# A change to a kernel

A Trainium2 kernel in Tile. Each change is traced through the code before it is run; then its result is given, and at the end why.

## The inputs

From the reference program:

~~~python
D_MODEL = 1024
BATCH = 1
SEQ = 512
DEPTH = 2
N_MIXERS = 2
NORM_EPS = 1e-6
GDN_K_HEADS = 8
GDN_V_HEADS = 16
GDN_HEAD_K = 128
GDN_HEAD_V = 128
GDN_CONV = 4
GDN_CHUNK = 64
GDN_QK = GDN_K_HEADS * GDN_HEAD_K
GDN_V = GDN_V_HEADS * GDN_HEAD_V
GDN_CONV_DIM = 2 * GDN_QK + GDN_V
GDN_PROJ = GDN_CONV_DIM + GDN_V + 2 * GDN_V_HEADS
SC_WIDTH = 2 * D_MODEL
SC_CONV = 3
SC_PROJ = 4 * SC_WIDTH
N_GDN_LAYERS = (DEPTH + 1) // 2
N_SC_LAYERS = DEPTH // 2
kernel_name = "hybrid_gdn_shortconv_sandwich"
_drawn_inputs = setup_inputs
def setup_inputs(seed: int = 0) -> dict:
    key = jax.random.key(seed)
    ks = jax.random.split(key, 12)
    f32 = jnp.float32
    x = jax.random.normal(ks[0], (BATCH, SEQ, D_MODEL), f32)
    pre_norm_w = 1.0 + 0.05 * jax.random.normal(ks[1], (DEPTH, D_MODEL), f32)
    post_norm_w = 1.0 + 0.05 * jax.random.normal(ks[2], (DEPTH, D_MODEL), f32)
    gdn_w_in = jax.random.normal(ks[3], (N_GDN_LAYERS, D_MODEL, GDN_PROJ), f32) * D_MODEL ** -0.5
    gdn_conv_w = jax.random.normal(ks[4], (N_GDN_LAYERS, GDN_CONV, GDN_CONV_DIM), f32) * GDN_CONV ** -0.5
    gdn_A_log = jnp.log(jax.random.uniform(ks[5], (N_GDN_LAYERS, GDN_V_HEADS), f32, 1.0, 16.0))
    dt = jnp.exp(jax.random.uniform(ks[6], (N_GDN_LAYERS, GDN_V_HEADS), f32,
                                    float(np.log(1e-3)), float(np.log(1e-1))))
    gdn_dt_bias = dt + jnp.log(-jnp.expm1(-dt))
    gdn_norm_w = 1.0 + 0.05 * jax.random.normal(ks[7], (N_GDN_LAYERS, GDN_HEAD_V), f32)
    gdn_w_out = jax.random.normal(ks[8], (N_GDN_LAYERS, GDN_V, D_MODEL), f32) * GDN_V ** -0.5
    sc_w_in = jax.random.normal(ks[9], (N_SC_LAYERS, D_MODEL, SC_PROJ), f32) * D_MODEL ** -0.5
    sc_conv_w = jax.random.normal(ks[10], (N_SC_LAYERS, SC_CONV, SC_WIDTH), f32) * SC_CONV ** -0.5
    sc_w_out = jax.random.normal(ks[11], (N_SC_LAYERS, SC_WIDTH, D_MODEL), f32) * SC_WIDTH ** -0.5
    return {"x": x, "pre_norm_w": pre_norm_w, "post_norm_w": post_norm_w,
            "gdn_w_in": gdn_w_in, "gdn_conv_w": gdn_conv_w, "gdn_A_log": gdn_A_log,
            "gdn_dt_bias": gdn_dt_bias, "gdn_norm_w": gdn_norm_w, "gdn_w_out": gdn_w_out,
            "sc_w_in": sc_w_in, "sc_conv_w": sc_conv_w, "sc_w_out": sc_w_out}
def setup_inputs(seed=0):
    import zlib
    import numpy as np
    out = dict(_drawn_inputs(seed))
    spreads = {}
    factors = {}
    for name, (base, spread) in spreads.items():
        noise = np.random.default_rng([zlib.crc32(name.encode()), seed]).standard_normal(out[name].shape)
        drawn = base * np.exp(spread * noise) if base else spread * noise
        out[name] = __import__('jax').numpy.asarray(drawn.astype(out[name].dtype))
    for name, factor in factors.items():
        out[name] = (out[name] * factor).astype(out[name].dtype)
    return out
~~~

## The kernel

This version passes the check below. Parts that the changes do not touch are left out, as marked.

~~~python
from contextlib import ExitStack, contextmanager
import numpy as np
import concourse.bass as bass
import concourse.tile as tile
from concourse import mybir
from concourse.masks import make_identity
from concourse._compat import with_exitstack
F32 = mybir.dt.float32
F32R = mybir.dt.float32r
I32 = mybir.dt.int32
AF = mybir.ActivationFunctionType
ALU = mybir.AluOpType
PSUM = bass.MemoryType.PSUM
DRAM = bass.MemoryType.DRAM
P = 128
T = 512
H = T // 2
D = 1024
KD = D // P
NH = 16
NKH = 8
NC = T // P
QK = NKH * P
VW = NH * P
EPS = 1e-6
SCW = 2048
NSC = SCW // P
C_PRE0, C_CONV = 0, 8
C_SCC = C_CONV + 128
C_NW = C_SCC + 48
NCOLS = C_NW + 1
TC = dict(schedule_with_timeline_sim=True)
BASE = 1000000
MM = 0.217
ADJ = {
# ... lines 36 to 49 left out
class Pump:
    def __init__(self, tc):
        self.tc, self.now, self.chains = tc, 0.0, []
    def prio(self, off):
        self.tc.cur_priority = BASE + int((self.now + off) * 100)
    def add(self, chain, off=-10):
        code = chain.gi_code
        args = [chain.gi_frame.f_locals[n] for n in code.co_varnames[:code.co_argcount]]
        name = code.co_name + "".join(
            str(getattr(a, "g", a)) for a in args if isinstance(a, int) or hasattr(a, "g"))
        self.chains.append([self.now, chain, off, name, 0])
        self._step(self.chains[-1])
    def _step(self, item):
        keep = self.tc.cur_priority
        self.prio(item[2])
        try:
            d = next(item[1])
            if isinstance(d, tuple):
                item[4] += 1
                d = max(0.0, d[0] + ADJ.get("%s:%d" % (item[3], item[4]), 0.0))
            item[0] = self.now + d
        except StopIteration:
            self.chains.remove(item)
        self.tc.cur_priority = keep
    def run(self):
        for item in sorted(self.chains, key=lambda c: c[0]):
            if item in self.chains and item[0] <= self.now:
                self._step(item)
    def pe(self, us, run=True):
        self.now += us
        if run:
            self.run()
    def idle(self):
        self.now = max(self.now + 0.1, min(c[0] for c in self.chains))
        self.run()
@with_exitstack
def trunk_kernel(ctx, tc, xT, x, cols, rows, eye, post0, pre1, post1, w_in, w_out, sw_in, sw_out, out):
# ... lines 87 to 89 left out
    w_in_v = w_in.rearrange("(k p) n -> p k n", p=P)
    w_out_v = w_out.rearrange("(k p) n -> p k n", p=P)
# ... lines 92 to 94 left out
    cst = ctx.enter_context(tc.tile_pool(name="cst", bufs=1))
    dram = ctx.enter_context(tc.tile_pool(name="dram", bufs=1, space=DRAM))
    wp = ctx.enter_context(tc.tile_pool(name="wp", bufs=2))
    ps_p = ctx.enter_context(tc.tile_pool(name="ps_p", bufs=2, space=PSUM))
    ps_d = ctx.enter_context(tc.tile_pool(name="ps_d", bufs=4, space=PSUM))
    ps_o = ctx.enter_context(tc.tile_pool(name="ps_o", bufs=2, space=PSUM))
    ident = cst.tile([P, P], F32, name="ident")
    make_identity(nc, ident)
    ones = cst.tile([P, P], F32, name="ones")
    nc.vector.memset(ones, 1.0)
    utri = cst.tile([P, P], F32, name="utri")
    nc.gpsimd.affine_select(out=utri, in_=ones, pattern=[[1, P]], compare_op=ALU.is_ge,
                            fill=0.0, base=0, channel_multiplier=-1)
    ltri = cst.tile([P, P], F32, name="ltri")
    nc.gpsimd.affine_select(out=ltri, in_=ones, pattern=[[-1, P]], compare_op=ALU.is_ge,
                            fill=0.0, base=-1, channel_multiplier=1)
    col = cst.tile([P, NCOLS], F32, name="col")
    nc.scalar.dma_start(out=col, in_=cols)
    rowp = cst.tile([P, 32], F32, name="rowp")
    def ccol(i):
        return col[:, i:i + 1]
    @contextmanager
    def at(off):
        keep = tc.cur_priority
        pump.prio(off)
        yield
        tc.cur_priority = keep
    def after(ins, other, sync=False):
        kind = mybir.DependencyClass.Sync if sync else mybir.DependencyClass.NoSync
        tc.add_manual_dep(ins.ins, other.ins.name, mybir.DependencyInfo(kind, mybir.DependencyReason.DATA),
                          reason="order of activation tables")
    def pd(shape, name):
        return ps_d.tile(shape, F32, tag="pd", name=name)
    def split(dst_hi, dst_lo, src, pool_lo=False, dve_hi=False):
        if dve_hi:
            nc.vector.tensor_copy(dst_hi, src)
        else:
            nc.scalar.copy(dst_hi, src)
        eng = nc.gpsimd if pool_lo else nc.vector
        eng.tensor_tensor(out=dst_lo, in0=src, in1=dst_hi.bitcast(F32), op=ALU.subtract)
    def weights(src, pool_lo=False, dve_hi=False, store=None):
        _, kk, n = src.shape
        raw = wp.tile([P, kk, n], F32, tag="wraw", name="wraw", bufs=3)
        nc.sync.dma_start(out=raw, in_=src)
        hi, lo = store or (wp.tile([P, kk, n], F32R, tag="w" + t, name="w" + t) for t in ("hi", "lo"))
        split(hi, lo, raw, pool_lo=pool_lo, dve_hi=dve_hi)
        return hi, lo
    def mm3(ps, lh, ll, rh, rl, start, stop):
        nc.tensor.matmul(ps, lhsT=lh, rhs=rh, start=start, stop=False)
        nc.tensor.matmul(ps, lhsT=lh, rhs=rl, start=False, stop=False)
        nc.tensor.matmul(ps, lhsT=ll, rhs=rh, start=False, stop=stop)
    def unit(src, rhs, t=slice(0, T), pool_lo=False, dve_hi=False):
        K, m, n = len(rhs), src.shape[2], t.stop - t.start
        with at(-16):
            hi, lo = weights(src, pool_lo, dve_hi)
        ps = ps_p.tile([P, n], F32, tag="pp", name="pp")
        for k in range(K):
            mm3(ps[:m], hi[:, k], lo[:, k], rhs[k][0][:, t], rhs[k][1][:, t], k == 0, k == K - 1)
            pump.pe(3 * MM * n / T)
        return ps
    def rsqrt(pool, y, shape, tag, eng=None):
        r = pool.tile(shape, F32, tag=tag + "r", name=tag + "r")
        t = pool.tile(shape, F32, tag=tag + "t", name=tag + "t")
        nc.vector.tensor_scalar(out=r.bitcast(I32), in0=y.bitcast(I32), scalar1=-0.5, scalar2=float(0x5f3759df),
                                op0=ALU.mult, op1=ALU.add)
        eng = eng or nc.gpsimd
        for _ in range(3):
            eng.tensor_tensor(out=t, in0=r, in1=r, op=ALU.mult)
            eng.tensor_tensor(out=t, in0=t, in1=y, op=ALU.mult)
            eng.tensor_scalar(out=t, in0=t, scalar1=-0.5, scalar2=1.5, op0=ALU.mult, op1=ALU.add)
            eng.tensor_tensor(out=r, in0=r, in1=t, op=ALU.mult)
        return r
    og_d = dram.tile([2, 3, P, 4, T], F32, name="og_d")
    gt_d = dram.tile([2, NH, T], F32, name="gt_d")
    dt_d = dram.tile([NH, P, NC, P], F32, name="dt_d")
    gt = ctx.enter_context(tc.tile_pool(name="gt", bufs=1))
    hp = ctx.enter_context(tc.tile_pool(name="hp", bufs=1))
    es = ctx.enter_context(tc.tile_pool(name="es", bufs=2))
    sm = ctx.enter_context(tc.tile_pool(name="sm", bufs=2))
    hh, hl = (hp.tile([P, 8, T], F32R, name=n) for n in ("hh", "hl"))
    hT = [(hh[:, k], hl[:, k]) for k in range(KD)]
    NVB = 4
    beta, nG, neG, edec, eGl = (gt.tile([P, NH, NC], F32, name=n) for n in ("beta", "nG", "neG", "edec", "eGl"))
    class G:
        def __init__(self, g):
            self.g = g
            self.kT, self.qT, self.ktok, self.nv, self.qkd, self.qg = {}, {}, {}, {}, [], []
            self.nq, self.est, self.nz, self.solved, self.done, self.ngate = 0, 0, 0, False, False, 0
            self.xdone = False
    groups = [G(g) for g in range(4)]
    tc_pe = ctx.enter_context(tc.manual_schedule(engines={mybir.EngineType.PE}))
    with ExitStack() as L0:
        dl = L0.enter_context(tc.tile_pool(name="dl", bufs=2))
        def wide(name):
            ts = [es.tile([P, n, T], F32, tag=t, name=name + t, bufs=1) for n, t in ((4, "Na"), (2, "Nb"), (2, "X"))]
            return [t[:, i] for t in ts for i in range(t.shape[1])]
        xt = [es.tile([P, 4, T], F32, tag="Na", name="xtNa", bufs=1), es.tile([P, 2, T], F32, tag="Nb", name="xtNb", bufs=1)]
        xt = [t[:, i] for t in xt for i in range(t.shape[1])]
        xt += [dl.tile([P, T], F32, tag="ktok", name="xtk", bufs=4) for _ in range(2)]
        sq = [dl.tile([P, 4, T], F32, tag="E", name="sqx", bufs=3) for _ in range(2)]
        sq = [sq[k // 4][:, k % 4] for k in range(KD)]
        xh = [dl.tile([P, 4, T], F32R, tag="zT", name="xh") for _ in range(2)]
        xl = [(dl, "nv", NVB)] * 4 + [(es, "qkd", 4)] * 4
        xop = [(xh[k // 4][:, k % 4], xl[k][0].tile([P, T], F32R, tag=xl[k][1], name="xl", bufs=xl[k][2]))
               for k in range(KD)]
        def start_w(src, load=True):
            raw = wp.tile([P, KD, src.shape[2]], F32, tag="wraw", name="wraw", bufs=3)
            if load:
                nc.sync.dma_start(out=raw, in_=src)
            return raw
        def start_split(raw, hi_eng, lo_eng, store=None, ks=slice(0, KD)):
            hi, lo = store or [wp.tile(list(raw.shape), F32R, tag="w" + n, name="w" + n) for n in ("hi", "lo")]
            (nc.scalar.copy if hi_eng is nc.scalar else hi_eng.tensor_copy)(hi[:, ks], raw[:, ks])
            lo_eng.tensor_tensor(out=lo[:, ks], in0=raw[:, ks], in1=hi[:, ks].bitcast(F32), op=ALU.subtract)
            return hi, lo
        warm = sm.tile([P, 1], F32, tag="warm", name="warm", bufs=1)
# ... lines 211 to 225 left out
        wm = ps_o.tile([P, P], F32, tag="po", name="wm")
        for _ in range(14):
            nc.tensor.matmul(wm, lhsT=ones, rhs=ones, start=True, stop=True)
        def square(k, eng):
            if eng is nc.scalar:
                nc.scalar.activation(sq[k], xt[k], AF.Square)
            else:
                eng.tensor_tensor(out=sq[k], in0=xt[k], in1=xt[k], op=ALU.mult)
        def xadd(a, b, eng):
            eng.tensor_tensor(out=sq[a], in0=sq[a], in1=sq[b], op=ALU.add)
        gate_w = [es.tile([P, KD, 32], F32R, tag="acc", name="wg") for _ in range(2)]
        w_1 = [wp.tile([P, KD, P], F32R, tag="w" + n, name="w" + n) for n in ("hi", "lo")]
# ... lines 238 to 254 left out
        psb, ps1 = (ps_p.tile([P, T], F32, tag="pp", name="pp" + n) for n in "b1")
# ... lines 256 to 258 left out
        ba = es.tile([32, T], F32, tag="vT", name="ba")
# ... lines 260 to 262 left out
        def sums():
            for c in range(NC):
                nc.tensor.matmul(ss[:, c:c + 1], lhsT=sq[KD - 1][:, c * P:(c + 1) * P], rhs=ones[:, 0:1],
                                 start=True, stop=True)
            nc.vector.tensor_scalar(out=rx, in0=ss, scalar1=1.0 / D, scalar2=EPS, op0=ALU.mult, op1=ALU.add)
            nc.scalar.activation(rx, rx, AF.Sqrt)
            nc.vector.reciprocal(rx, rx)
            nc.scalar.activation(na, rowp[:, 16:32], AF.Exp)
            nc.vector.tensor_scalar_mul(na, na, -1.0)
        bcs = dl.tile([P, T], F32, tag="S", name="bcs")
        rx = sm.tile([P, NC], F32, tag="rx", name="rx", bufs=1)
        na = sm.tile([P, NH], F32, tag="na", name="na", bufs=1)
        y, m, t, u, r = (sm.tile([P, NH, NC], F32, tag="gs" + n, name="gs" + n, bufs=1) for n in "ymtur")
        g = sm.tile([P, NH, NC], F32, tag="gg", name="gg", bufs=1)
        gr = dl.tile([NH, 2, T], F32, tag="E", name="gr", bufs=3)
        flat = lambda a: a.rearrange("p h c -> p (h c)")
        gates_done, before_silu, dt0 = [], [], []
        def start_keys(ps):
            pn = dl.tile([P, T], F32, tag="qg", name="pn", bufs=4)
            nc.vector.tensor_tensor(out=pn, in0=ps, in1=bcs, op=ALU.mult)
            return pn
        def start_gates():
            bc = pd([P, T], "bc")
            for c in range(NC):
                nc.tensor.matmul(bc[:, c * P:(c + 1) * P], lhsT=rx[:, c:c + 1].to_broadcast([P, P]), rhs=ident,
                                 start=True, stop=True)
            pt = pd([P, NC, 32], "pt")
            for c in range(NC):
                nc.tensor.transpose(out=pt[:, c], in_=ba[:, c * P:(c + 1) * P], identity=ident[:32, :32])
            nc.scalar.copy(bcs, bc)
            gx = es.tile([P, NC, 32], F32, tag="vT", name="gx")
            nc.vector.tensor_tensor(out=gx, in0=pt, in1=rx[:, :, None].to_broadcast([P, NC, 32]), op=ALU.mult)
            pv = gx.rearrange("p c h -> p h c")
            nc.vector.tensor_tensor(out=y, in0=pv[:, NH:], in1=rowp[:, 0:16, None].to_broadcast([P, NH, NC]),
                                    op=ALU.add)
            nc.vector.scalar_tensor_tensor(out=m, in0=y, scalar=-1.0, in1=y, op0=ALU.mult, op1=ALU.min)
            key0 = start_keys(ps1)
            nc.scalar.activation(t, m, AF.Exp)
            nc.scalar.activation(g, pv[:, :NH], AF.Exp, scale=-1.0)
            nc.vector.tensor_scalar_add(u, t, 1.0)
            nc.scalar.activation(m, u, AF.Ln)
            nc.vector.reciprocal(r, u)
            nc.vector.scalar_tensor_tensor(out=t, in0=u, scalar=-1.0, in1=t, op0=ALU.add, op1=ALU.subtract)
            nc.vector.tensor_tensor(out=t, in0=t, in1=r, op=ALU.mult)
            nc.vector.tensor_scalar_add(g, g, 1.0)
            nc.vector.reciprocal(beta, g)
            nc.vector.tensor_tensor(out=m, in0=m, in1=t, op=ALU.subtract)
            nc.vector.scalar_tensor_tensor(out=y, in0=y, scalar=0.0, in1=m, op0=ALU.max, op1=ALU.add)
            nc.vector.tensor_tensor(out=g, in0=y, in1=na[:, :, None].to_broadcast([P, NH, NC]), op=ALU.mult)
            return key0
# ... lines 313 to 325 left out
            def rows():
                nc.scalar.activation(gr[:, 1], pr[:NH], AF.Exp)
                nc.scalar.copy(gr[:, 0], pr[:NH])
                nc.sync.dma_start(out=gt_d.rearrange("a h t -> h a t"), in_=gr)
# ... lines 330 to 333 left out
        def decay_tables(g, gg=None):
            def select(gb):
                return nc.gpsimd.affine_select(out=gb, in_=gb, pattern=[[0, gb.shape[1]], [1, P]], compare_op=ALU.is_ge,
                                               fill=-1e30, base=0, channel_multiplier=-1)
            if g == 0:
                for h in range(4):
                    gb = dl.tile([P, NC, P], F32, tag="d2" if h < 3 else "Vr", name="gb", bufs=3 if h < 3 else 1)
# ... lines 341 to 344 left out
                    pump.pe(0.9, False)
                    nc.vector.tensor_tensor(out=gb, in0=src, in1=nG[:, h, :, None].to_broadcast([P, NC, P]), op=ALU.add)
                    select(gb)
                    nc.scalar.activation(gb, gb, AF.Exp)
                    nc.sync.dma_start(out=dt_d[h], in_=gb)
                    dt0.append(gb)
                return
            hs = slice(4 * g, 4 * g + 4)
            tag, nb = ("E", 3) if g == 1 else ("zT", 2)
            gb = dl.tile([P, 4 * NC, P], F32, tag=tag, name="gb", bufs=nb)
# ... lines 355 to 367 left out
        def c_tables(g):
            while nunit[0] < 10 + 4 * (g - 2):
                yield 1
            decay_tables(g)
        def conv_silu(ps, ct, dst):
            acc = es.tile([P, T], F32, tag="acc", name="acc")
            w = lambda j: ccol(C_CONV + 4 * ct + j)
            nc.scalar.activation(acc, ps, AF.Copy, scale=w(3))
            for j in (2, 1, 0):
                s = 3 - j
                nc.vector.scalar_tensor_tensor(out=acc[:, s:], in0=ps[:, :T - s], scalar=w(j), in1=acc[:, s:],
                                               op0=ALU.mult, op1=ALU.add)
            return lambda: nc.scalar.activation(dst, acc, AF.Silu)
        DC = 8
        nunit, started, fence, normed_k, parity = [4], [], [], [], []
        def in_unit(ct):
            nunit[0] += 1
            first = nunit[0] <= 8
            ps = unit(w_in_v[:, :, ct * P:(ct + 1) * P], xop if first else hT, pool_lo=True,
                      dve_hi=nunit[0] < 9)
            if first:
                pn = dl.tile([P, T], F32, tag="qg", name="pn", bufs=4)
                with at(0):
                    nc.vector.tensor_tensor(out=pn, in0=ps, in1=bcs, op=ALU.mult)
                return pn
            return ps
        def u_kq(gs, kh, w, ps=None):
            ps = ps or in_unit((QK // P if w == 0 else 0) + 2 * gs.g + kh)
            tl = dl.tile([P, T], F32, tag="qT" if w else "kT", name="kq", bufs=4 if w else 6)
            pump.add(c_kq(gs, kh, w, ps, tl), 0)
# ... lines 398 to 411 left out
        def u_v(gs, a):
            ps = in_unit(2 * NKH + 4 * gs.g + a)
            vT = es.tile([P, T], F32, tag="vT", name="vT")
            with at(0):
                conv_silu(ps, 2 * NKH + 4 * gs.g + a, vT)()
            pump.add(c_v(gs, a, vT))
        def c_v(gs, a, vT):
            nv_live[0] += 1
            nv = dl.tile([P, NC, P], F32, tag="nv", name="nv", bufs=NVB)
# ... lines 421 to 430 left out
        def u_z(gs, a):
            if a == 0:
                gs.zT = dl.tile([P, 4, T], F32, tag="zT", name="zT")
            ps = in_unit(2 * NKH + NH + 4 * gs.g + a)
            with at(0):
                nc.scalar.activation(gs.zT[:, a], ps, AF.Silu)
            gs.nz += 1
        def norms(tl, ss):
            junk = dl.tile([P, P], F32, tag="junk", name="junk", bufs=1)
            tok = pd([P, NC, P], "tok")
            for c in range(NC):
                nc.tensor.transpose(out=tok[:, c], in_=tl[:, c * P:(c + 1) * P], identity=ident)
            pump.pe(0.43, False)
            for c in range(NC):
                last_sq = nc.scalar.activation(junk, tok[:, c], AF.Square, accum_out=ss[:, c:c + 1])
            nc.vector.tensor_scalar_add(ss, ss, EPS)
            return tok, last_sq
        def c_qnorm(gs, kh):
            while len(gs.kT) < 2 or gs.est <= kh:
                yield 0.5
            yield (15,)
            ss = sm.tile([P, NC], F32, tag="ssq", name="ssq")
            norms(gs.qT[kh], ss)
            nc.vector.tensor_scalar_mul(gs.epsa[:, kh], ss, EPS * P)
            gs.nq += 1
        def c_est(gs, kh):
# ... lines 457 to 460 left out
            if kh == 0:
                gs.nrm = dl.tile([P, 2, NC], F32, tag="nrm", name="nrm")
                gs.epsa = dl.tile([P, 2, NC], F32, tag="epsa", name="epsa")
                gs.bp, gs.nbp, gs.bpe = (dl.tile([P, 4, NC], F32, tag=n, name=n) for n in ("bp", "nbp", "bpe"))
                gs.E = dl.tile([P, 16, P], F32, tag="E", name="E", bufs=3)
            yield (11 if g else 4,)
            ss = sm.tile([P, NC], F32, tag="ssn", name="ssn")
            tok, last_sq = norms(kT, ss)
            ktok = dl.tile([P, NC, P], F32, tag="ktok", name="ktok", bufs=4)
# ... lines 470 to 479 left out
            rk2 = sm.tile([P, 1, NC], F32, tag="rk2", name="rk2")
            nc.vector.reciprocal(rk2[:, 0], ss)
            h2, g2 = slice(2 * kh, 2 * kh + 2), slice(4 * g + 2 * kh, 4 * g + 2 * kh + 2)
            nc.vector.scalar_tensor_tensor(out=gs.nbp[:, h2], in0=beta[:, g2], scalar=-1.0,
                                           in1=rk2.to_broadcast([P, 2, NC]), op0=ALU.mult, op1=ALU.mult)
            for r in range(2):
                hl_, h = 2 * kh + r, 4 * g + 2 * kh + r
                if g == 0:
                    dt = dt0[h]
                else:
                    dt = es.tile([P, NC, P], F32, tag="dt", name="dt")
                    nc.sync.dma_start(out=dt, in_=dt_d[h])
                Eh = gs.E[:, 4 * hl_:4 * hl_ + 4]
                for c in range(NC):
                    if g < 1:
                        last_e = nc.vector.scalar_tensor_tensor(out=Eh[:, c], in0=kk[:, c], scalar=gs.nbp[:, hl_, c:c + 1],
                                                                in1=dt[:, c], op0=ALU.mult, op1=ALU.mult)
                    else:
                        nc.scalar.activation(Eh[:, c], kk[:, c], AF.Copy, scale=gs.nbp[:, hl_, c:c + 1])
                if g >= 1:
                    nc.vector.tensor_tensor(out=Eh, in0=Eh, in1=dt, op=ALU.mult)
            if kte == 0:
                nc.vector.tensor_copy(ktok, tok)
            if g == 0:
                fence[:] = last_e, last_sq
            nc.vector.tensor_scalar_mul(gs.bp[:, h2], gs.nbp[:, h2], -1.0)
            nc.vector.tensor_tensor(out=gs.bpe[:, h2], in0=gs.bp[:, h2], in1=edec[:, g2], op=ALU.mult)
            rk = rsqrt(sm, ss, [P, NC], "rk")
            nc.gpsimd.tensor_tensor(out=gs.nrm[:, kh], in0=ss, in1=rk, op=ALU.mult)
            gs.est += 1
            if gs.est == 2:
                pump.add(c_solve(gs))
        def c_solve(gs):
# ... lines 513 to 516 left out
            E = gs.E
            blk = lambda i, n=32: slice(n * i, n * i + n)
            if not parity:
                odd = sm.tile([P, 1], F32, tag="odd", name="odd", bufs=1)
                nc.vector.tensor_reduce(out=odd, in_=ident.rearrange("p (a c k) -> p c a k", c=2, k=16)[:, 1],
                                        op=ALU.add, axis=mybir.AxisListType.XY)
                par = gt.tile([P, 16, 2], F32, name="par")
# ... lines 524 to 527 left out
            Na = es.tile([P, 2048], F32, tag="Na", name="Na", bufs=1)
            N = Na[:, :1024].rearrange("p (i j) -> p i j", j=32)
            X = Na[:, 1024:1536].rearrange("p (m j) -> p m j", j=32)
            C = Na[:, 1536:].rearrange("p (a i) -> p a i", i=32)
# ... lines 532 to 537 left out
            for i in range(31, 0, -1):
                m0 = i // 2
                w = 16 - m0
                t = es.tile([P, 136], F32, tag="tm", name="tm")
                tv = t[:, :i * w].rearrange("p (m j) -> p m j", j=i)
                nc.vector.tensor_tensor(out=tv, in0=N[:, i:i + 1, 0:i].to_broadcast([P, w, i]),
                                        in1=X[:, m0:, i:i + 1].to_broadcast([P, w, i]), op=ALU.mult)
                nc.vector.tensor_tensor(out=X[:, m0:, 0:i], in0=X[:, m0:, 0:i], in1=tv, op=ALU.add)
            Nb = es.tile([P, 1024], F32, tag="Nb", name="Nb", bufs=1)
            R = Nb[:, :512].rearrange("p (a i) -> p a i", i=32)
            Z = Nb[:, 512:].rearrange("p (a i) -> p a i", i=32)
            nc.vector.transpose(out=R.rearrange("p a (m c) -> p m c a", c=2), in_=Na[:, 1024:1536])
            V = es.tile([P, 16, 64], F32, tag="X", name="X", bufs=1)
# ... lines 551 to 553 left out
            for b in range(4):
                (nc.gpsimd.tensor_copy if b % 2 else nc.scalar.copy)(E[blk(b), :, blk(b)], R[blk(b)])
            gs.xdone = True
            yield ((48, 42, 42, 42)[gs.g],)
            for stage in range(2):
# ... lines 559 to 567 left out
                for h in range(2):
                    b0, b1 = blk(2 * h), blk(2 * h + 1)
                    copy = nc.scalar.copy if h else nc.vector.tensor_copy
                    if stage == 0:
                        copy(Z[b1], ps[h][b1])
                    else:
                        if h == 0:
                            nc.vector.transpose(out=V[b1, :, blk(0)], in_=ps[0][b0])
                        copy(E[b0, :, b1], ps[h][b0])
                pump.pe(2.5, False)
                yield (1.5,)
            lo, up = blk(0, 64), blk(1, 64)
            for stage in range(2):
                for hf in range(2):
                    ps = pd([P, 8, 64], "pdw")
                    for a in range(8):
# ... lines 584 to 586 left out
                        else:
                            nc.tensor.matmul(ps[lo, a], lhsT=V[up, hc], rhs=E[up, hc, up], start=True, stop=True)
                    hs = blk(hf, 8)
                    copy = nc.vector.tensor_copy if hf < 1 else nc.scalar.copy
                    if stage == 0:
                        copy(V[up, hs], ps[up])
                    else:
                        copy(E[lo, hs, up], ps[lo])
                pump.pe(2.0, False)
                yield (1.5,)
            gs.solved = True
        def c_q(gs):
# ... lines 599 to 601 left out
            for kh in range(2):
# ... lines 603 to 608 left out
                for r in range(2):
                    a = 2 * kh + r
                    dt = es.tile([P, NC, P], F32, tag="dt", name="dtq")
                    nc.sync.dma_start(out=dt, in_=dt_d[4 * g + a])
                    qkd = es.tile([P, NC, P], F32, tag="qkd", name="qkd", bufs=4)
                    nc.vector.tensor_tensor(out=qkd, in0=kq, in1=dt, op=ALU.mult)
                    gs.qkd.append(qkd)
                    eg = es.tile([P, T], F32, tag="eg", name="eg", bufs=1)
                    nc.sync.dma_start(out=eg, in_=gt_d[1, 4 * g + a:4 * g + a + 1, :].to_broadcast([P, T]))
                    qg = dl.tile([P, T], F32, tag="qg", name="qg", bufs=4)
# ... lines 619 to 622 left out
        def c_delta(gs):
# ... lines 624 to 626 left out
            S = None
            for c in range(NC):
                s = slice(c * P, (c + 1) * P)
                if c > 0:
                    X = dl.tile([P, 4, P], F32, tag="d2", name="X2", bufs=3)
# ... lines 632 to 646 left out
                if c < NC - 1:
                    Vk = dl.tile([P, 4, P], F32, tag="d2", name="Vk", bufs=3)
                    for a in range(4):
                        nc.scalar.activation(Vk[:, a], u[:, a], AF.Copy, scale=gs.bpe[:, a, c:c + 1])
                Vr = dl.tile([P, 4, P], F32, tag="Vr", name="Vr", bufs=1)
                for a in range(4):
                    nc.scalar.activation(Vr[:, a], u[:, a], AF.Copy, scale=gs.bp[:, a, c:c + 1])
                yield (1.6,)
                Sp = S
                if c < NC - 1:
# ... lines 657 to 661 left out
                    Sn = dl.tile([P, 4, P], F32, tag="S", name="S")
# ... lines 663 to 669 left out
                    S = Sn
# ... lines 671 to 674 left out
                po = ps_o.tile([P, 4, P], F32, tag="po", name="po")
# ... lines 676 to 687 left out
        def c_gate(gs, c, po):
            g = gs.g
            s = slice(c * P, (c + 1) * P)
            junk = dl.tile([P, P], F32, tag="junk", name="junk", bufs=1)
            so = dl.tile([P, 4], F32, tag="so", name="so")
            for a in range(4):
                nc.scalar.activation(junk, po[:, a], AF.Square, accum_out=so[:, a:a + 1])
            fy = dl.tile([P, 4], F32, tag="fy", name="fy")
# ... lines 696 to 702 left out
            of = dl.tile([P, 4, P], F32, tag="d3", name="of", bufs=2)
# ... lines 704 to 711 left out
            og = dl.tile([P, 4, P], F32, tag="d3", name="og", bufs=2)
            nc.vector.scalar_tensor_tensor(out=og, in0=pt, scalar=ccol(C_NW), in1=gs.zT[:, :, s],
                                           op0=ALU.mult, op1=ALU.mult)
            if g < 3:
                oh = dl.tile([P, 4, P], F32R, tag="d3", name="ohs", bufs=2)
# ... lines 717 to 719 left out
            else:
                if c == 0:
                    gs.oh = dl.tile([P, 4, T], F32R, tag="E", name="oh3", bufs=3)
                    gs.ol = dl.tile([P, 4, T], F32R, tag="zT", name="ol3")
                split(gs.oh[:, :, s], gs.ol[:, :, s], og)
            gs.ngate += 1
        def room_kq(gs):
            return gs.g < 3 or groups[gs.g - 3].done
        def room_q(gs):
            return gs.g < 2 or len(groups[gs.g - 2].qg) == 4
        def room_v(gs):
            return nv_live[0] < NVB
        def room_z(gs):
            return gs.g < 2 or groups[gs.g - 2].ngate == NC
# ... lines 734 to 742 left out
        first = groups[0]
        def start_unit(w, kh, q, hooks={}):
            ps = ps_p.tile([P, T], F32, tag="pp", name="pp")
            for k in range(KD):
                mm3(ps, w[0][:, k], w[1][:, k], *xop[k], k == 0, k == KD - 1)
                pump.pe(3 * MM)
                hooks.get(k, lambda: None)()
            u_kq(first, kh, q, start_keys(ps))
        def start_h(ks):
            for k in ks:
                hf = es.tile([P, T], F32, tag="dt", name="hf")
                ins = nc.vector.scalar_tensor_tensor(out=hf, in0=xt[k], scalar=ccol(C_PRE0 + k), in1=bcs,
                                                     op0=ALU.mult, op1=ALU.mult)
                after(ins, fence[0])
                split(hh[:, k], hl[:, k], hf, pool_lo=True)
# ... lines 758 to 772 left out
        for gs in groups:
            pump.add(c_delta(gs))
        def work(todo):
            while todo:
                for i, (room, emit) in enumerate(todo[:8]):
                    if room():
                        todo.pop(i)
                        emit()
                        break
                else:
                    pump.idle()
        work(todo)
        def load_o(h, hi, lo):
            nc.sync.dma_start(out=hi.bitcast(F32), in_=og_d[0, h // 4, :, h % 4, :])
            nc.sync.dma_start(out=lo.bitcast(F32), in_=og_d[1, h // 4, :, h % 4, :])
# ... lines 788 to 793 left out
        yt = [es.tile([P, 2, D], F32, tag="Na", name="ytNa", bufs=1)]
        yt = [yt[0][:, 0], yt[0][:, 1]] + [es.tile([P, D], F32, tag=t, name="yt" + t, bufs=1) for t in ("Nb", "X")]
        wide = [slice(512 * n, 512 * n + 512) for n in range(2)]
        wx = dl.tile([P, 2, 2, 512], F32R, tag="E", name="wx", bufs=3)
        n_w = [0]
        def out_products(h0, cs, n, pool_lo):
            banks = [ps_p.tile([P, 512], F32, tag="pp", name="pa") for _ in cs]
            for kk in range(4):
                with at(-16):
                    hi, lo = weights(w_out_v[:, h0 + 2 * kk:h0 + 2 * kk + 2, wide[n]], pool_lo=pool_lo,
                                     store=(wx[:, 0], wx[:, 1]) if n_w[0] % 3 == 2 else None)
                n_w[0] += 1
                for c, ps in zip(cs, banks):
                    for k in range(2):
                        h, s = 2 * kk + k, slice(c * P, (c + 1) * P)
                        mm3(ps, oT[h0 + h][0][:, s], oT[h0 + h][1][:, s], hi[:, k], lo[:, k], h == 0, h == 7)
                        pump.pe(3 * MM)
            return banks
        for cs in ((0, 1), (2, 3)):
            for n in range(2):
                banks = out_products(0, cs, n, True)
                with at(-20):
                    for c, ps in zip(cs, banks):
                        nc.scalar.copy(yt[c][:, wide[n]], ps)
        while groups[2].ngate < NC:
            pump.idle()
        with at(-20):
            for h in range(8, 12):
                oT.append((dl.tile([P, T], F32R, tag="kT", name="oh2", bufs=6),
                           dl.tile([P, T], F32R, tag="qT", name="ol2", bufs=4)))
# ... lines 824 to 826 left out
        with at(-10):
            pw0, pw1 = ([es.tile([P, 512], F32, tag=tag, name="pw" + tag) for _ in range(2)] for tag in ("dt", "vT"))
# ... lines 829 to 831 left out
        def c_norms(hf):
            cs = (2 * hf, 2 * hf + 1)
            xr = {}
            with at(-20):
                for c in cs:
                    for n in range(2):
                        xr[c, n] = es.tile([P, 512], F32, tag="qkd", name="xr", bufs=4)
                        nc.sync.dma_start(out=xr[c, n], in_=x[c * P:(c + 1) * P, wide[n]])
            so = sm.tile([P, 2, 2], F32, tag="gsy", name="so1", bufs=1)
            for n in range(2):
                while nB[hf] <= n:
                    yield 0.4
                for c in cs:
                    junk = es.tile([P, 512], F32, tag="eg", name="junk1", bufs=1)
                    nc.scalar.activation(junk, yt[c][:, wide[n]], AF.Square, accum_out=so[:, c % 2, n:n + 1])
            def inverse_rms(so, name):
                n = so.shape[1]
                ms = sm.tile([P, n], F32, tag="gst", name=name, bufs=1)
                nc.vector.tensor_reduce(out=ms, in_=so, op=ALU.add, axis=mybir.AxisListType.X)
                nc.vector.tensor_scalar(out=ms, in0=ms, scalar1=1.0 / D, scalar2=EPS, op0=ALU.mult, op1=ALU.add)
                return rsqrt(sm, ms, [P, n], "rk")
            r0 = inverse_rms(so, "r0")
            hs = {}
            for c in cs:
                so2 = sm.tile([P, 1, 2], F32, tag="gsm", name="so2", bufs=1)
                for n in range(2):
                    y = yt[c][:, wide[n]]
                    nc.vector.scalar_tensor_tensor(out=y, in0=y, scalar=r0[:, c % 2:c % 2 + 1], in1=pw0[n],
                                                   op0=ALU.mult, op1=ALU.mult)
                    nc.gpsimd.tensor_tensor(out=y, in0=y, in1=xr[c, n], op=ALU.add)
                    junk = es.tile([P, 512], F32, tag="eg", name="junk2", bufs=1)
                    nc.scalar.activation(junk, y, AF.Square, accum_out=so2[:, 0, n:n + 1])
                r1 = inverse_rms(so2, "r1")
                for n in range(2):
                    hs[c, n] = es.tile([P, 512], F32, tag="acc", name="hs")
                    nc.vector.scalar_tensor_tensor(out=hs[c, n], in0=yt[c][:, wide[n]], scalar=r1, in1=pw1[n],
                                                   op0=ALU.mult, op1=ALU.mult)
                yield (14 if c == cs[0] else 3,)
                for n in range(2):
                    pt = pd([P, 4, P], "pxr")
                    for a in range(4):
                        nc.tensor.transpose(out=pt[:, a], in_=hs[c, n][:, a * P:(a + 1) * P], identity=ident)
                    pump.pe(0.43, False)
                    m = slice(c * P, (c + 1) * P)
                    split(hh[:, 4 * n:4 * n + 4, m], hl[:, 4 * n:4 * n + 4, m], pt)
            yield (2,)
            normed[hf] = 1
        for hf in range(2):
# ... lines 880 to 882 left out
            for n in range(2):
                cs = (2 * hf, 2 * hf + 1)
                banks = out_products(8, cs, n, False)
                with at(-20):
                    for c, ps in zip(cs, banks):
                        nc.vector.tensor_tensor(out=yt[c][:, wide[n]], in0=ps, in1=yt[c][:, wide[n]], op=ALU.add)
                nB[hf] += 1
    with ExitStack() as L1:
        yp = L1.enter_context(tc.tile_pool(name="yp", bufs=1, reuse_waits="tile"))
        NSPLIT = 3
        with ExitStack() as LS:
            sp = LS.enter_context(tc.tile_pool(name="sp", bufs=2, reuse_waits="tile"))
            yh = yp.tile([P, NSC, T], F32R, tag="yh", name="yh1")
            yl = yp.tile([P, NSC, T], F32R, tag="yl", name="yl1")
            tails = {}
            def short_conv(g, m):
                w = lambda j: ccol(C_SCC + 3 * g + j)
                L = m.stop - m.start
# ... lines 901 to 903 left out
                us = sp.tile([P, L], F32, tag="us", name="us")
                nc.scalar.copy(us, pu)
                pc = unit(src(2), hT, m)
                cu = sp.tile([P, h + L], F32, tag="cu", name="cu")
# ... lines 908 to 910 left out
                if m.stop < T:
                    tails[g] = sp.tile([P, 2], F32, tag="tail", name="tail", bufs=NSPLIT)
                    nc.scalar.copy(tails[g], cu[:, L - 2:])
                ac = sp.tile([P, L], F32, tag="ac", name="ac")
# ... lines 915 to 923 left out
                zs = sp.tile([P, L], F32, tag="zs", name="zs")
# ... lines 925 to 937 left out
        with ExitStack() as LF:
            fp = LF.enter_context(tc.tile_pool(name="fp", bufs=2))
            pw = fp.tile([P, D], F32, name="pw", bufs=1)
            nc.sync.dma_start(out=pw, in_=post1.to_broadcast([P, D]))
            eps_t = fp.tile([P, 1], F32, name="eps_t", bufs=1)
            nc.vector.memset(eps_t, EPS)
            acc = [pd([P, 512], "pf") for _ in range(4)]
            acc += [ps_o.tile([P, 512], F32, tag="po", name="pf") for _ in range(2)]
            acc += [ps_p.tile([P, 512], F32, tag="pp", name="pf") for _ in range(2)]
            acc = [acc[2 * c:2 * c + 2] for c in range(NC)]
            def product(k, w, c, n):
                s, m = slice(c * P, (c + 1) * P), slice(512 * n, 512 * n + 512)
                mm3(acc[c][n], yh[:, k, s], yl[:, k, s], w[0][:, 0, m], w[1][:, 0, m], k == 0, k == NSC - 1)
                pump.pe(3 * MM)
            LAST = 3
# ... lines 953 to 965 left out
            for c in range(NC):
                ob = fp.tile([P, D], F32, tag="ob", name="ob")
                so = fp.tile([P, 2], F32, tag="so2", name="so2")
                for n in range(2):
# ... lines 970 to 973 left out
                    sq = fp.tile([P, 512], F32, tag="sq2", name="sq2")
# ... lines 975 to 979 left out
                rs = fp.tile([P, 1], F32, tag="rs2", name="rs2")
# ... lines 981 to 1009 left out
def kernel(**inputs):
# ... lines 1011 to 1014 left out
    for name, a in _layout(inputs).items():
        a = np.ascontiguousarray(a)
        arrays[f"in_{name}_dram"] = a
        args.append(nc.dram_tensor(f"in_{name}_dram", a.shape, mybir.dt.from_np(a.dtype), kind="ExternalInput").ap())
    args.append(nc.dram_tensor("out_0_dram", (T, D), F32, kind="ExternalOutput").ap())
# ... lines 1020 to 1024 left out
~~~

## The check

Each version is built for the chip and then run in the instruction-level simulator with its race detector on. The run must end, and the outputs must be finite and agree with the reference within bounds. A version can fail by a data race, a semaphore race, a deadlock, NaN or inf, wrong values, a read of memory that it has not written, or a refusal by the build. The simulator fills memory that was never written with NaN and refuses most reads of bytes that still belong to an earlier tile. Tile gives a tile its slot at its first write; tiles of one tag take their slots in the order in which the code first writes them, while other ready work may be reordered; a deadlock over slots is found when the kernel is built. The race detector takes semaphore waits and drains, with what follows from them, as order. Queue order serves between TensorE's matmuls and transposes, except in the row-tile case below; on another engine it does not order a compute instruction's write after an earlier compute instruction's read, whatever the distance. It also counts as data races, when nothing orders them, two engines on one PSUM bank and 32-partition quadrant, reads included; two matmuls from different row tiles of one tiling mode into one bank and quadrant; and two Pool instructions in which different Q7 cores both read or both write the same 16 partitions, the cores being counted from each operand's start partition. A wait on an engine's compute instruction covers its earlier compute instructions. Most reads of SBUF or PSUM bytes last written under another tensor's name are refused, padding included.

## Change 1, to the kernel above

~~~diff
--- before.py
+++ after.py
@@ -125,44 +125,39 @@
                           reason="order of activation tables")
     def pd(shape, name):
         return ps_d.tile(shape, F32, tag="pd", name=name)
-    def split(dst_hi, dst_lo, src, pool_lo=False, dve_hi=False):
-        if dve_hi:
-            nc.vector.tensor_copy(dst_hi, src)
-        else:
-            nc.scalar.copy(dst_hi, src)
-        eng = nc.gpsimd if pool_lo else nc.vector
-        eng.tensor_tensor(out=dst_lo, in0=src, in1=dst_hi.bitcast(F32), op=ALU.subtract)
-    def weights(src, pool_lo=False, dve_hi=False, store=None):
+    def split(dst_hi, dst_lo, src, hi_eng=None):
+        (nc.scalar.copy if hi_eng is None else hi_eng.tensor_copy)(dst_hi, src)
+        nc.vector.tensor_tensor(out=dst_lo, in0=src, in1=dst_hi.bitcast(F32), op=ALU.subtract)
+    def weights(src, hi_eng=None, store=None):
         _, kk, n = src.shape
         raw = wp.tile([P, kk, n], F32, tag="wraw", name="wraw", bufs=3)
         nc.sync.dma_start(out=raw, in_=src)
         hi, lo = store or (wp.tile([P, kk, n], F32R, tag="w" + t, name="w" + t) for t in ("hi", "lo"))
-        split(hi, lo, raw, pool_lo=pool_lo, dve_hi=dve_hi)
+        split(hi, lo, raw, hi_eng)
         return hi, lo
     def mm3(ps, lh, ll, rh, rl, start, stop):
         nc.tensor.matmul(ps, lhsT=lh, rhs=rh, start=start, stop=False)
         nc.tensor.matmul(ps, lhsT=lh, rhs=rl, start=False, stop=False)
         nc.tensor.matmul(ps, lhsT=ll, rhs=rh, start=False, stop=stop)
-    def unit(src, rhs, t=slice(0, T), pool_lo=False, dve_hi=False):
+    def unit(src, rhs, t=slice(0, T), hi_eng=None):
         K, m, n = len(rhs), src.shape[2], t.stop - t.start
         with at(-16):
-            hi, lo = weights(src, pool_lo, dve_hi)
+            hi, lo = weights(src, hi_eng)
         ps = ps_p.tile([P, n], F32, tag="pp", name="pp")
         for k in range(K):
             mm3(ps[:m], hi[:, k], lo[:, k], rhs[k][0][:, t], rhs[k][1][:, t], k == 0, k == K - 1)
             pump.pe(3 * MM * n / T)
         return ps
-    def rsqrt(pool, y, shape, tag, eng=None):
+    def rsqrt(pool, y, shape, tag):
         r = pool.tile(shape, F32, tag=tag + "r", name=tag + "r")
         t = pool.tile(shape, F32, tag=tag + "t", name=tag + "t")
         nc.vector.tensor_scalar(out=r.bitcast(I32), in0=y.bitcast(I32), scalar1=-0.5, scalar2=float(0x5f3759df),
                                 op0=ALU.mult, op1=ALU.add)
-        eng = eng or nc.gpsimd
         for _ in range(3):
-            eng.tensor_tensor(out=t, in0=r, in1=r, op=ALU.mult)
-            eng.tensor_tensor(out=t, in0=t, in1=y, op=ALU.mult)
-            eng.tensor_scalar(out=t, in0=t, scalar1=-0.5, scalar2=1.5, op0=ALU.mult, op1=ALU.add)
-            eng.tensor_tensor(out=r, in0=r, in1=t, op=ALU.mult)
+            nc.gpsimd.tensor_tensor(out=t, in0=r, in1=r, op=ALU.mult)
+            nc.gpsimd.tensor_tensor(out=t, in0=t, in1=y, op=ALU.mult)
+            nc.gpsimd.tensor_scalar(out=t, in0=t, scalar1=-0.5, scalar2=1.5, op0=ALU.mult, op1=ALU.add)
+            nc.gpsimd.tensor_tensor(out=r, in0=r, in1=t, op=ALU.mult)
         return r
     og_d = dram.tile([2, 3, P, 4, T], F32, name="og_d")
     gt_d = dram.tile([2, NH, T], F32, name="gt_d")
@@ -346,7 +341,6 @@
                     nc.vector.tensor_tensor(out=gb, in0=src, in1=nG[:, h, :, None].to_broadcast([P, NC, P]), op=ALU.add)
                     select(gb)
                     nc.scalar.activation(gb, gb, AF.Exp)
-                    nc.sync.dma_start(out=dt_d[h], in_=gb)
                     dt0.append(gb)
                 return
             hs = slice(4 * g, 4 * g + 4)
@@ -383,8 +377,7 @@
         def in_unit(ct):
             nunit[0] += 1
             first = nunit[0] <= 8
-            ps = unit(w_in_v[:, :, ct * P:(ct + 1) * P], xop if first else hT, pool_lo=True,
-                      dve_hi=nunit[0] < 9)
+            ps = unit(w_in_v[:, :, ct * P:(ct + 1) * P], xop if first else hT, hi_eng=nc.gpsimd)
             if first:
                 pn = dl.tile([P, T], F32, tag="qg", name="pn", bufs=4)
                 with at(0):
@@ -461,7 +454,7 @@
             if kh == 0:
                 gs.nrm = dl.tile([P, 2, NC], F32, tag="nrm", name="nrm")
                 gs.epsa = dl.tile([P, 2, NC], F32, tag="epsa", name="epsa")
-                gs.bp, gs.nbp, gs.bpe = (dl.tile([P, 4, NC], F32, tag=n, name=n) for n in ("bp", "nbp", "bpe"))
+                gs.bp, gs.bpe = (dl.tile([P, 4, NC], F32, tag=n, name=n) for n in ("bp", "bpe"))
                 gs.E = dl.tile([P, 16, P], F32, tag="E", name="E", bufs=3)
             yield (11 if g else 4,)
             ss = sm.tile([P, NC], F32, tag="ssn", name="ssn")
@@ -480,8 +473,7 @@
             rk2 = sm.tile([P, 1, NC], F32, tag="rk2", name="rk2")
             nc.vector.reciprocal(rk2[:, 0], ss)
             h2, g2 = slice(2 * kh, 2 * kh + 2), slice(4 * g + 2 * kh, 4 * g + 2 * kh + 2)
-            nc.vector.scalar_tensor_tensor(out=gs.nbp[:, h2], in0=beta[:, g2], scalar=-1.0,
-                                           in1=rk2.to_broadcast([P, 2, NC]), op0=ALU.mult, op1=ALU.mult)
+            nc.vector.tensor_tensor(out=gs.bp[:, h2], in0=beta[:, g2], in1=rk2.to_broadcast([P, 2, NC]), op=ALU.mult)
             for r in range(2):
                 hl_, h = 2 * kh + r, 4 * g + 2 * kh + r
                 if g == 0:
@@ -489,20 +481,14 @@
                 else:
                     dt = es.tile([P, NC, P], F32, tag="dt", name="dt")
                     nc.sync.dma_start(out=dt, in_=dt_d[h])
-                Eh = gs.E[:, 4 * hl_:4 * hl_ + 4]
                 for c in range(NC):
-                    if g < 1:
-                        last_e = nc.vector.scalar_tensor_tensor(out=Eh[:, c], in0=kk[:, c], scalar=gs.nbp[:, hl_, c:c + 1],
-                                                                in1=dt[:, c], op0=ALU.mult, op1=ALU.mult)
-                    else:
-                        nc.scalar.activation(Eh[:, c], kk[:, c], AF.Copy, scale=gs.nbp[:, hl_, c:c + 1])
-                if g >= 1:
-                    nc.vector.tensor_tensor(out=Eh, in0=Eh, in1=dt, op=ALU.mult)
+                    nc.scalar.activation(dt[:, c], dt[:, c], AF.Copy, scale=gs.bp[:, hl_, c:c + 1])
+                last_e = nc.vector.tensor_tensor(out=gs.E[:, 4 * hl_:4 * hl_ + 4], in0=kk, in1=dt, op=ALU.mult)
+                nc.sync.dma_start(out=dt_d[h], in_=dt)
             if kte == 0:
                 nc.vector.tensor_copy(ktok, tok)
             if g == 0:
                 fence[:] = last_e, last_sq
-            nc.vector.tensor_scalar_mul(gs.bp[:, h2], gs.nbp[:, h2], -1.0)
             nc.vector.tensor_tensor(out=gs.bpe[:, h2], in0=gs.bp[:, h2], in1=edec[:, g2], op=ALU.mult)
             rk = rsqrt(sm, ss, [P, NC], "rk")
             nc.gpsimd.tensor_tensor(out=gs.nrm[:, kh], in0=ss, in1=rk, op=ALU.mult)
@@ -542,7 +528,7 @@
                 tv = t[:, :i * w].rearrange("p (m j) -> p m j", j=i)
                 nc.vector.tensor_tensor(out=tv, in0=N[:, i:i + 1, 0:i].to_broadcast([P, w, i]),
                                         in1=X[:, m0:, i:i + 1].to_broadcast([P, w, i]), op=ALU.mult)
-                nc.vector.tensor_tensor(out=X[:, m0:, 0:i], in0=X[:, m0:, 0:i], in1=tv, op=ALU.add)
+                nc.vector.tensor_tensor(out=X[:, m0:, 0:i], in0=X[:, m0:, 0:i], in1=tv, op=ALU.subtract)
             Nb = es.tile([P, 1024], F32, tag="Nb", name="Nb", bufs=1)
             R = Nb[:, :512].rearrange("p (a i) -> p a i", i=32)
             Z = Nb[:, 512:].rearrange("p (a i) -> p a i", i=32)
@@ -555,6 +541,11 @@
                 (nc.gpsimd.tensor_copy if b % 2 else nc.scalar.copy)(E[blk(b), :, blk(b)], R[blk(b)])
             gs.xdone = True
             yield ((48, 42, 42, 42)[gs.g],)
+            def minus(act, dst, src):
+                if act:
+                    nc.scalar.activation(dst, src, AF.Copy, scale=-1.0)
+                else:
+                    nc.vector.tensor_scalar_mul(dst, src, -1.0)
             for stage in range(2):
                 ps = [pd([P, 16, 32], "pz") for _ in range(2)]
                 for a in range(16):
@@ -569,7 +560,7 @@
                     b0, b1 = blk(2 * h), blk(2 * h + 1)
                     copy = nc.scalar.copy if h else nc.vector.tensor_copy
                     if stage == 0:
-                        copy(Z[b1], ps[h][b1])
+                        minus(h, Z[b1], ps[h][b1])
                     else:
                         if h == 0:
                             nc.vector.transpose(out=V[b1, :, blk(0)], in_=ps[0][b0])
@@ -589,7 +580,7 @@
                     hs = blk(hf, 8)
                     copy = nc.vector.tensor_copy if hf < 1 else nc.scalar.copy
                     if stage == 0:
-                        copy(V[up, hs], ps[up])
+                        minus(hf, V[up, hs], ps[up])
                     else:
                         copy(E[lo, hs, up], ps[lo])
                 pump.pe(2.0, False)
@@ -649,8 +640,7 @@
                     for a in range(4):
                         nc.scalar.activation(Vk[:, a], u[:, a], AF.Copy, scale=gs.bpe[:, a, c:c + 1])
                 Vr = dl.tile([P, 4, P], F32, tag="Vr", name="Vr", bufs=1)
-                for a in range(4):
-                    nc.scalar.activation(Vr[:, a], u[:, a], AF.Copy, scale=gs.bp[:, a, c:c + 1])
+                nc.scalar.copy(Vr, u)
                 yield (1.6,)
                 Sp = S
                 if c < NC - 1:
@@ -754,7 +744,7 @@
                 ins = nc.vector.scalar_tensor_tensor(out=hf, in0=xt[k], scalar=ccol(C_PRE0 + k), in1=bcs,
                                                      op0=ALU.mult, op1=ALU.mult)
                 after(ins, fence[0])
-                split(hh[:, k], hl[:, k], hf, pool_lo=True)
+                split(hh[:, k], hl[:, k], hf)
         w_4 = []
         start_unit(w_2, 1, 0, {0: sums,
                                2: lambda: u_kq(first, 0, 0, start_gates())})
@@ -796,11 +786,11 @@
         wide = [slice(512 * n, 512 * n + 512) for n in range(2)]
         wx = dl.tile([P, 2, 2, 512], F32R, tag="E", name="wx", bufs=3)
         n_w = [0]
-        def out_products(h0, cs, n, pool_lo):
+        def out_products(h0, cs, n, hi_eng):
             banks = [ps_p.tile([P, 512], F32, tag="pp", name="pa") for _ in cs]
             for kk in range(4):
                 with at(-16):
-                    hi, lo = weights(w_out_v[:, h0 + 2 * kk:h0 + 2 * kk + 2, wide[n]], pool_lo=pool_lo,
+                    hi, lo = weights(w_out_v[:, h0 + 2 * kk:h0 + 2 * kk + 2, wide[n]], hi_eng,
                                      store=(wx[:, 0], wx[:, 1]) if n_w[0] % 3 == 2 else None)
                 n_w[0] += 1
                 for c, ps in zip(cs, banks):
@@ -811,7 +801,7 @@
             return banks
         for cs in ((0, 1), (2, 3)):
             for n in range(2):
-                banks = out_products(0, cs, n, True)
+                banks = out_products(0, cs, n, nc.gpsimd)
                 with at(-20):
                     for c, ps in zip(cs, banks):
                         nc.scalar.copy(yt[c][:, wide[n]], ps)
@@ -882,7 +872,7 @@
             pump.add(c_norms(hf), -25)
             for n in range(2):
                 cs = (2 * hf, 2 * hf + 1)
-                banks = out_products(8, cs, n, False)
+                banks = out_products(8, cs, n, nc.gpsimd)
                 with at(-20):
                     for c, ps in zip(cs, banks):
                         nc.vector.tensor_tensor(out=yt[c][:, wide[n]], in0=ps, in1=yt[c][:, wide[n]], op=ALU.add)
~~~

### Trace

1. Hunks in diff order.
- `split`, `weights`, `unit`: the hi copy goes to ScalarE or a named `hi_eng`; the lo subtract is always on VectorE. `rsqrt` loses `eng`.
- `decay_tables`, g == 0: the store `dt_d[h] <- gb` goes.
- `in_unit`: hi on GpSimd.
- `c_est`: `gs.nbp` goes; `gs.bp` is formed directly; `dt` is scaled in place by `bp`; E is one product `kk * dt`; `dt` is stored to `dt_d[h]`; `last_e` is bound every time.
- `c_solve`: `ALU.subtract` in the recurrence; a new `minus` for Z and V.
- `c_delta`: `Vr` is a plain copy of `u`.
- `start_h`, `out_products`: follow the new signatures.

2. `split` and its callers. `hi_eng=nc.gpsimd` gives `nc.gpsimd.tensor_copy(hi, raw)`, both in SBUF tiles of `wp` (or `wx`), so Pool meets no PSUM. The lo subtract has two SBUF inputs starting at partition 0, legal on VectorE. Where src is PSUM (`split(hh[...], hl[...], pt)` in `c_norms`), `hi_eng` is None, so the copy is ScalarE and the subtract VectorE with `pt` as its only PSUM input. These are cross-engine accesses to pool tiles, so they get semaphores. Pool instructions here span partitions 0..127 from start 0, so core k keeps its own 16 partitions.

3. Argument positions. `weights(src, hi_eng)` matches `weights(src, hi_eng=None, store=None)`; `out_products(8, cs, n, nc.gpsimd)` matches its new fourth parameter; `unit(src(2), hT, m)` still lands `m` on `t`. Could a left-out line still pass `pool_lo` or `eng`? No printed call does after the diff; the left-out lines do not settle it.

4. `gs.bp`. `beta[:, g2]` is [P, 2, NC] and `rk2.to_broadcast([P, 2, NC])` has the same shape as the removed line used. Formerly nbp = -beta·rk2 and bp = -nbp, so the values of bp are unchanged. It is written before the scaling activations and before `gs.bpe` reads it. No printed line still reads `gs.nbp`: the two scale uses and the negation are all removed.

5. The scaling. For g = 0, `dt = dt0[h]`, h = 0..3, the exponentiated `gb` tiles (tag "d2" for 0..2, "Vr" for 3). `nc.scalar.activation(dt[:, c], dt[:, c], AF.Copy, scale=gs.bp[:, hl_, c:c + 1])` covers c = 0..3; each reads and writes the same elements once, with a [P, 1] scale, as ScalarE permits. Then E[:, 4·hl_ : 4·hl_+4] is [P, 4, P], and `kk` and `dt` are [P, NC, P] with NC = 4. If `kk` is in PSUM, it is the only PSUM input. Previously E = (-bp_j)·kk·dt; now E = +bp_j·kk·dt. The magnitude is equal, the sign is flipped, in every group.

6. Does the solver flip back everywhere? The recurrence was `X[:, m0:, 0:i] += N[i, 0:i] * X[.., i]`, i = 31 down to 1, with N = -A; at i = 31, m0 = 15 and w = 1; at i = 16, m0 = 8 and w = 8; at i = 1, m0 = 0 and w = 16. With N = +A, subtracting gives the same X for the same starting X. The start of X and N is in left-out lines of `c_solve`, so whether X begins without E's sign is unseen there.

7. Merging to 64. For a block [[a, 0], [b, c]] the inverse's off-diagonal block is -c⁻¹ b a⁻¹, linear in b. Stage 0 yields Z from the off-diagonal E and a diagonal inverse; `minus(h, Z[b1], ps[h][b1])` negates it once: h = 0 on VectorE, h = 1 on ScalarE. Stage 1 copies with no sign. `V[b1, :, blk(0)]` comes from stage 1's `ps[0][b0]`, already signed. One negation cancels one flipped E.

8. Merging to 128. Stage 0 `minus(hf, V[up, hs], ps[up])` covers hf = 0 and 1, eight columns each, [64, 8, 64] both sides. Stage 1 reads `lhsT=V[up, hc]` with `rhs=E[up, hc, up]`, where E[up, :, up] is by then a finished inverse, so no second flip is needed. All halves are signed exactly once. `minus` is defined after the first long yield, before either loop, and captures no argument of the chain.

9. Output side. Is beta applied once to the intra-chunk output? `c_q` loads `dt` from `dt_d[4 * g + a]` and forms `qkd = kq * dt`. The affine_select pattern (free minus partition ≥ 0) and the per-partition `nG` make the partition the source token j, and bp_j at chunk c is exactly a scale on row j of chunk c. `Vr` formerly carried bp_j on that contraction index; it is now `nc.scalar.copy(Vr, u)`. So sum over j of kq·dt·bp_j·u_j is preserved. `Vk` keeps `bpe`. The matmul that consumes `Vr` is left out.

10. Order of `dt_d`. For g ≥ 1 the tables are stored unscaled by `decay_tables`, loaded in `c_est`, scaled and stored back to the same head; the dependencies through DRAM tile `dt_d` (RAW for the store, WAR for the re-store) are tracked. For g = 0 the only writer is now `c_est`. Can `c_q` be traced before `c_est`'s store? Its opening wait (lines 599-601) is left out. A `gs.xdone` flag is set in `c_solve`, which is added only when `gs.est == 2`, and no printed line reads it; `c_qnorm` waits on `gs.est <= kh` before counting `nq`. Those flags are consistent with a `c_q` after `c_est`, but the line itself is unseen, so this remains the main open point.

11. Slots. `dt` (tag "dt", two slots) now lives until its store completes. Heads r = 0 and 1 take two slots; kh = 1 waits for kh = 0's stores, which need only an activation already traced. For g = 0 the "d2" and "Vr" tiles are freed by `c_est`'s E product and store; X2, Vk and Vr of `c_delta` come after the solution of E. The stores need nothing from `c_delta`, so no cycle forms.

12. The fence. `last_e` is a VectorE instruction and `after(ins, fence[0])` places `hf` after it on the same engine. `last_e` needs ScalarE's scaling, which needs `bp` from VectorE traced earlier; `hf` is traced later and feeds none of these. The `hf` lo split moving from Pool to VectorE adds a later reader only. No loop closes.

13. Weighing. The sign change is undone once in each of the three solver levels, bp moves from `Vr` to `qkd` on the same index, and no operand breaks an engine rule. The riskiest access is `nc.sync.dma_start(out=dt, in_=dt_d[4 * g + a])` in `c_q`, which must follow `nc.sync.dma_start(out=dt_d[h], in_=dt)`; tracked DRAM dependencies close it if traced in that order. A reverse order would give a read of unwritten memory for g = 0. The forecast is a pass.

Verdict before the run: it passes the check (chance of passing: 75 in 100).

### Result

The version passed the check.

## Why change 1 passed

A near version was refused by the build:

~~~text
ValueError: I-504: Engine Pool is invalid for TensorScalarPtr instruction. Must be DVE. A scalar_tensor_tensor runs only on the Vector engine (DVE), and the compiler refuses the program. Use nc.vector.scalar_tensor_tensor
  line 77, in run: self._step(item)
  line 66, in _step: d = next(item[1])
  line 492, in c_est: rk = rsqrt(sm, ss, [P, NC], "rk")
  line 158, in rsqrt: nc.gpsimd.scalar_tensor_tensor(out=t, in0=t, scalar=-0.5, in1=y, op0=ALU.mult, op1=ALU.mult)
~~~

From that version to this one:

~~~diff
--- before.py
+++ after.py
@@ -156,6 +156,7 @@
         for _ in range(3):
             nc.gpsimd.tensor_tensor(out=t, in0=r, in1=r, op=ALU.mult)
-            nc.gpsimd.scalar_tensor_tensor(out=t, in0=t, scalar=-0.5, in1=y, op0=ALU.mult, op1=ALU.mult)
-            nc.gpsimd.scalar_tensor_tensor(out=r, in0=t, scalar=1.5, in1=r, op0=ALU.add, op1=ALU.mult)
+            nc.gpsimd.tensor_tensor(out=t, in0=t, in1=y, op=ALU.mult)
+            nc.gpsimd.tensor_scalar(out=t, in0=t, scalar1=-0.5, scalar2=1.5, op0=ALU.mult, op1=ALU.add)
+            nc.gpsimd.tensor_tensor(out=r, in0=r, in1=t, op=ALU.mult)
         return r
     og_d = dram.tile([2, 3, P, 4, T], F32, name="og_d")
~~~

Negating a factor only negates the product, and subtracting a product equals adding its negative, so the sign moves are safe arithmetic. E loses its minus, and `op=ALU.subtract`, `minus(h, Z[b1], ps[h][b1])` and `minus(hf, V[up, hs], ps[up])` each restore it once. `bp` leaves `Vr` and enters `dt`, which `c_q` loads into `qkd`. The left-out lines of `c_delta`, `c_q` and `c_solve` are taken from the pass.

The easy break lies in `rsqrt`, where the change removes `eng` and fixes the loop on `nc.gpsimd`. Every step must then be an operation that Pool accepts. `nc.gpsimd.tensor_tensor(out=t, in0=t, in1=y, op=ALU.mult)` and the `tensor_scalar` with the immediates -0.5 and 1.5 meet that.

The near version fused the last three instructions of the same Newton step into two `nc.gpsimd.scalar_tensor_tensor` calls. The message names the first, with `scalar=-0.5`, reached from `c_est`: "Engine Pool is invalid for TensorScalarPtr instruction. Must be DVE." That rule comes from the message. Expanding the pair into three instructions changes no algebra, since `(-0.5*r*r*y + 1.5)*r` is computed either way. The build's refusal gives no program for the near version, so its values were not run.

On a chip. No chip run of this version is shown, and a pass in the simulator leaves that open.

The trace in hindsight. No single step decided it: steps 5 to 9 carry the sign and `bp` correctly, but `rsqrt` appears only as "loses `eng`" in step 1, and step 13's "no operand breaks an engine rule" was stated without testing its Pool instructions.

Step 12 is false in "adds a later reader only": the moved subtract also writes `hl[:, k]`, now from VectorE. The fence conclusion stands.

Step 6's counts (15 and 1, 8 and 8, 0 and 16) recount correctly. Step 10's "stored unscaled by `decay_tables`" for g ≥ 1, the start of X in step 6, the reader of `Vr` in step 9 and the opening wait of `c_q` rested on left-out lines. The pass settles the doubts about stale callers and about reading `dt_d` before its store.

To carry over. When a helper's engine parameter is replaced by a fixed `nc.gpsimd`, check each operation in its loop for legality on Pool; by the message, `scalar_tensor_tensor` runs only on the Vector engine.
